# A change to a kernel

A Trainium2 kernel in Tile. Each change is traced through the code before it is run; then its result is given, and at the end why.

## The inputs

From the reference program:

~~~python
D_MODEL = 1024
BATCH = 1
SEQ = 2048
DEPTH = 1
CHUNK = 64
D_MIX = 2 * D_MODEL
SSD_WIDTH = D_MIX // 2
SSD_HEAD_DIM = 64
SSD_HEADS = SSD_WIDTH // SSD_HEAD_DIM
SSD_GROUPS = 2
SSD_STATE = 128
SSD_CONV = 4
SSD_XBC = SSD_WIDTH + 2 * SSD_GROUPS * SSD_STATE
ML_WIDTH = D_MIX - SSD_WIDTH
ML_HEADS = 8
ML_HEAD_DIM = ML_WIDTH // ML_HEADS
ML_CONV = 4
IN_COLS = (SSD_WIDTH + SSD_XBC + SSD_HEADS) + (4 * ML_WIDTH + 2 * ML_HEADS)
MOE_GROUPS = 4
EXPERTS_PER_GROUP = 8
N_EXPERTS = MOE_GROUPS * EXPERTS_PER_GROUP
TOP_K = 2
D_EXPERT = D_MODEL // 2
EPS = 1e-6
STAB_INIT = -1e30
kernel_name = "hybrid_ssd_mlstm_hiermoe_block"
_drawn_inputs = setup_inputs
def setup_inputs(seed: int = 0) -> dict:
    key = jax.random.key(seed)
    ks = jax.random.split(key, 26)
    nrm = lambda k, s, sc: jax.random.normal(k, s, jnp.float32) * sc
    dt0 = jnp.exp(jax.random.uniform(ks[6], (DEPTH, SSD_HEADS), jnp.float32, math.log(1e-3), math.log(1e-1)))
    return {
        "x": jax.random.normal(ks[0], (BATCH, SEQ, D_MODEL), jnp.float32),
        "norm1_w": 1.0 + nrm(ks[1], (DEPTH, D_MODEL), 0.02),
        "w_in": nrm(ks[2], (DEPTH, D_MODEL, IN_COLS), D_MODEL ** -0.5),
        "ssd_conv_w": nrm(ks[3], (DEPTH, SSD_CONV, SSD_XBC), SSD_CONV ** -0.5),
        "ssd_conv_b": nrm(ks[4], (DEPTH, SSD_XBC), 0.02),
        "ssd_dt_bias": dt0 + jnp.log(-jnp.expm1(-dt0)),
        "ssd_a_log": jnp.log(jax.random.uniform(ks[5], (DEPTH, SSD_HEADS), jnp.float32, 1.0, 16.0)),
        "ssd_d": 1.0 + nrm(ks[7], (DEPTH, SSD_HEADS), 0.1),
        "ssd_norm_w": 1.0 + nrm(ks[8], (DEPTH, SSD_WIDTH), 0.02),
        "ml_conv_w": nrm(ks[9], (DEPTH, ML_CONV, 2 * ML_WIDTH), ML_CONV ** -0.5),
        "ml_conv_b": nrm(ks[10], (DEPTH, 2 * ML_WIDTH), 0.02),
        "ml_i_bias": nrm(ks[11], (DEPTH, ML_HEADS), 0.1),
        "ml_f_bias": 3.0 + 3.0 * jax.random.uniform(ks[12], (DEPTH, ML_HEADS), jnp.float32),
        "ml_norm_w": 1.0 + nrm(ks[13], (DEPTH, ML_WIDTH), 0.02),
        "w_out": nrm(ks[14], (DEPTH, D_MIX, D_MODEL), D_MIX ** -0.5),
        "norm2_w": 1.0 + nrm(ks[15], (DEPTH, D_MODEL), 0.02),
        "router_g_w": nrm(ks[16], (DEPTH, D_MODEL, MOE_GROUPS), D_MODEL ** -0.5),
        "router_g_b": nrm(ks[17], (DEPTH, MOE_GROUPS), 0.01),
        "router_e_w": nrm(ks[18], (DEPTH, D_MODEL, N_EXPERTS), D_MODEL ** -0.5),
        "router_e_b": nrm(ks[19], (DEPTH, N_EXPERTS), 0.01),
        "exp_w_gate": nrm(ks[20], (DEPTH, N_EXPERTS, D_MODEL, D_EXPERT), D_MODEL ** -0.5),
        "exp_w_up": nrm(ks[21], (DEPTH, N_EXPERTS, D_MODEL, D_EXPERT), D_MODEL ** -0.5),
        "exp_w_down": nrm(ks[22], (DEPTH, N_EXPERTS, D_EXPERT, D_MODEL), D_EXPERT ** -0.5),
        "norm_f_w": 1.0 + nrm(ks[23], (D_MODEL,), 0.02),
    }
def setup_inputs(seed=0):
    import zlib
    import numpy as np
    out = dict(_drawn_inputs(seed))
    spreads = {}
    factors = {'ssd_norm_w': 10.332,
     'ml_conv_b': 4.011,
     'ml_i_bias': 64.0,
     'ml_norm_w': 16.059,
     'router_g_b': 28.155,
     'router_e_b': 19.045,
     'norm_f_w': 8.469,
     'norm2_w': 4.923}
    for name, (base, spread) in spreads.items():
        noise = np.random.default_rng([zlib.crc32(name.encode()), seed]).standard_normal(out[name].shape)
        drawn = base * np.exp(spread * noise) if base else spread * noise
        out[name] = __import__('jax').numpy.asarray(drawn.astype(out[name].dtype))
    for name, factor in factors.items():
        out[name] = (out[name] * factor).astype(out[name].dtype)
    return out
~~~

## The kernel

This version passes the check below. Parts that the changes do not touch are left out, as marked.

~~~python
from contextlib import ExitStack
import concourse.bass as bass
import concourse.tile as tile
from concourse import mybir
from concourse._compat import with_exitstack
F32 = mybir.dt.float32
F32R = mybir.dt.float32r
I32 = mybir.dt.int32
U32 = mybir.dt.uint32
AF = mybir.ActivationFunctionType
OP = mybir.AluOpType
PSUM = bass.MemoryType.PSUM
DRAM = bass.MemoryType.DRAM
D = 1024
S = 2048
T = 512
NB = S // T
L = 128
NC = T // L
KD = D // 128
SH = 16
MH = 8
NE = 32
NG = 4
FE = 512
EPS = 1e-6
NEG = -1e30
Z0, X0, B0, DT0, Q0, K0, V0, O0, I0 = 0, 1024, 2048, 2560, 2576, 3600, 4624, 5648, 6672
KSCALE = 128 ** -0.5
RAW, WK, AHEAD, XG = 4, 26, 4, 1
FIRST = 10
WB = 5
def bc(ap, shape):
    return ap.to_broadcast(shape)
@with_exitstack
def hybrid_block_kernel(ctx, tc, x, norm1_w, w_in, ssd_conv_w, ssd_conv_b, ssd_dt_bias, ssd_a_log,
                        ssd_d, ssd_norm_w, ml_conv_w, ml_conv_b, ml_i_bias, ml_f_bias, ml_norm_w,
                        w_out, norm2_w, router_g_w, router_g_b, router_e_w, router_e_b,
                        exp_w_gate, exp_w_up, exp_w_down, norm_f_w, out, nblk=NB, dbg=None):
    nc = tc.nc
    V, A, G, PE = nc.vector, nc.scalar, nc.gpsimd, nc.tensor
    dbg = dbg or {}
    consts = ctx.enter_context(tc.tile_pool(name="consts", bufs=1))
    dram = ctx.enter_context(tc.tile_pool(name="dram", bufs=1, space=DRAM))
    x1d = dram.tile([S, D], F32, name="x1d")
    rx, mx = ExitStack(), ExitStack()
    rt = rx.enter_context(tc.tile_pool(name="rt", bufs=1, side="right"))
    ps_s = ctx.enter_context(tc.tile_pool(name="ps_s", bufs=2, space=PSUM))
    ps_y = ctx.enter_context(tc.tile_pool(name="ps_y", bufs=2, space=PSUM))
    pers = mx.enter_context(tc.tile_pool(name="pers", bufs=1))
    hp = mx.enter_context(tc.tile_pool(name="hp", bufs=2))
    ring = mx.enter_context(tc.tile_pool(name="ring", bufs=5))
    blk = mx.enter_context(tc.tile_pool(name="blk", bufs=1))
    gcol = mx.enter_context(tc.tile_pool(name="gcol", bufs=2))
    wp = mx.enter_context(tc.tile_pool(name="wp", bufs=2))
    tmp = mx.enter_context(tc.tile_pool(name="tmp", bufs=2))
    ps_acc = mx.enter_context(tc.tile_pool(name="ps_acc", bufs=4, space=PSUM))
    def sc(shape, name):
        return ps_s.tile(shape, F32, name=name, tag="sc")
    def x_load(b):
        xt = []
        for i in range(4):
            if i % 2 == 0:
                xi = ring.tile([128, 2, D], F32, name="xi", tag="ring")
            nc.sync.dma_start(xi[:, i % 2, :], x[b * T + i * 128:b * T + i * 128 + 128, :])
            xt.append(xi[:, i % 2, :])
        return xt
    x0 = x_load(0)
    it = tmp.tile([128, 128], I32, name="it", tag="ta")
    G.iota(it, pattern=[[1, 128]], base=0, channel_multiplier=-1)
    ident = consts.tile([128, 128], F32, name="ident")
    V.tensor_scalar(ident, it, 0.0, None, op0=OP.is_equal)
    tri = consts.tile([128, 128], F32, name="tri")
    V.tensor_scalar(tri, it, 0.0, None, op0=OP.is_ge)
    neg = consts.tile([128, 128], F32, name="neg")
    V.tensor_scalar(neg, tri, 1.0, -NEG, op0=OP.subtract, op1=OP.mult)
    ones = consts.tile([128, 128], F32, name="ones")
    V.memset(ones, 1.0)
    selA = consts.tile([128, 24], F32R, name="selA")
    V.tensor_tensor(selA[:, 0:16], ident[:, 0:16], ident[:, 32:48], op=OP.add)
    V.tensor_tensor(selA[:, 16:24], ident[:, 64:72], ident[:, 96:104], op=OP.add)
    selB = consts.tile([64, 8], F32R, name="selB")
    V.tensor_tensor(selB, ident[0:64, 0:8], ident[0:64, 32:40], op=OP.add)
    tris = consts.tile([128, 128], F32, name="tris")
    V.tensor_scalar(tris, it, 0.0, None, op0=OP.is_gt)
    eio = consts.tile([128, NE], F32, name="eio")
    G.iota(eio, pattern=[[1, NE]], base=0, channel_multiplier=0, allow_small_or_imprecise_dtypes=True)
    gio = consts.tile([128, NE], F32, name="gio")
    G.iota(gio, pattern=[[1, NG], [0, NE // NG]], base=0, channel_multiplier=0,
           allow_small_or_imprecise_dtypes=True)
    tio = consts.tile([128, S // 128], F32, name="tio")
    G.iota(tio, pattern=[[128, S // 128]], base=0, channel_multiplier=1, allow_small_or_imprecise_dtypes=True)
    lst = dram.tile([NE * S, 8], I32, name="lst")
    ohs = consts.tile([128, NE], F32, name="ohs")
    V.memset(ohs, 0.0)
    cnt = consts.tile([1, NE + 1], I32, name="cnt")
    pcol = consts.tile([128, 172], F32, name="pcol")
    gb = consts.tile([128, 32], F32, name="gb")
    coef = consts.tile([128, 24], F32, name="coef")
    dco = consts.tile([128, SH], F32, name="dco")
    wg = consts.tile([128, KD, 64], F32R, name="wg")
    selg = consts.tile([64, 32], F32, name="selg")
    V.tensor_tensor(selg, ident[0:64, 0:32], ident[0:64, 32:64], op=OP.add)
    wr = consts.tile([128, KD, 36], F32, name="wr")
    rb = consts.tile([128, 36], F32, name="rb")
    CW_S, CW_M, CB_S, CB_M, N1, NS, NM, N2 = 0, 48, 112, 124, 140, 148, 156, 164
    if True:
        rows = tmp.tile([128, 2, 128], F32, name="rows", tag="th")
        V.memset(rows, 0.0)
        def prow(at, src, n):
            r, j = at % 124, at // 124
            G.dma_start(rows[r:r + n, j, :], src)
# ... lines 113 to 120 left out
        for j, w in ((0, 124), (1, 48)):
            pp = sc([128, 128], "pp")
            PE.transpose(pp[:, :w], rows[:w, j, :], ident[:w, :w])
            V.tensor_copy(pcol[:, j * 124:j * 124 + w], pp[:, :w])
        V.tensor_scalar(pcol[:, 0:N1], pcol[:, 0:N1], 0.5, None, op0=OP.mult)
        V.tensor_scalar(pcol[:, NM:NM + 8], pcol[:, NM:NM + 8], 0.5, None, op0=OP.mult)
        def brow(dst, src):
            nc.sync.dma_start(dst, src.to_broadcast([128, src.shape[1]]))
# ... lines 129 to 136 left out
        wgr = tmp.tile([128, KD, 32], F32, name="wgr", tag="cacc")
        w3 = w_in.rearrange("(k p) c -> p k c", p=128)
        nc.sync.dma_start(wgr[:, :, 0:16], w3[:, :, DT0:DT0 + 16])
        nc.sync.dma_start(wgr[:, :, 16:32], w3[:, :, I0:I0 + 16])
        for k in range(KD):
            n1 = pcol[:, N1 + k:N1 + k + 1]
            A.activation(wg[:, k, 0:32], wgr[:, k, :], AF.Copy, scale=n1)
# ... lines 144 to 148 left out
        nc.sync.dma_start(wr[:, :, 32:36], router_g_w.rearrange("(k p) c -> p k c", p=128))
        for k in range(KD):
            V.tensor_scalar(wr[:, k, :], wr[:, k, :], pcol[:, N2 + k:N2 + k + 1], None, op0=OP.mult)
    def rsqrt(pool, o, v, n):
        s = pool.tile([128, n], I32, name="rs_i", tag="rs_i", bufs=2)
        V.tensor_scalar(s, v.bitcast(I32), 1, None, op0=OP.arith_shift_right)
        V.tensor_scalar(s, s, -1.0, float(0x5F3759DF), op0=OP.mult, op1=OP.add)
        r = s.bitcast(F32)
        t = pool.tile([128, n], F32, name="rs_t", tag="rs_t", bufs=2)
        for i in range(3):
            V.tensor_tensor(t, r, r, op=OP.mult)
            V.scalar_tensor_tensor(t, t, -0.5, v, op0=OP.mult, op1=OP.mult)
            V.scalar_tensor_tensor(o, t, 1.5, r, op0=OP.add, op1=OP.mult)
            r = o
    hist = pers.tile([128, 28, 3], F32, name="hist")
    G.memset(hist, 0.0)
    st = pers.tile([128, 2, T], F32, name="st")
    G.memset(st, 0.0)
    cst = pers.tile([128, MH, 129], F32, name="cst")
    G.memset(cst, 0.0)
    mlast = pers.tile([8, 1], F32, name="mlast")
    V.memset(mlast, NEG)
    zro = tmp.tile([128, T], F32, name="zro", tag="th")
    V.memset(zro, 0.0)
    br1 = pers.tile([128, T], F32R, name="br1")
    V.tensor_copy(br1, zro)
    br2 = pers.tile([64, T], F32R, name="br2")
    V.tensor_copy(br2, zro[0:64])
    def split(hi, lo, src, w=None):
        if w is None:
            A.copy(hi, src)
            V.tensor_tensor(lo, src, hi.bitcast(F32), op=OP.subtract)
        else:
            A.activation(hi, src, AF.Copy, scale=w)
            V.scalar_tensor_tensor(lo, src, w, hi.bitcast(F32), op0=OP.mult, op1=OP.subtract)
    def wpieces(w, r0, nk, c0, scale=None):
        for kp in range(nk // 2):
            raw = wp.tile([128, 2, T], F32, name="raw", tag="raw")
            a = r0 + kp * 256
            nc.sync.dma_start(raw, w[a:a + 256, c0:c0 + T].rearrange("(k p) c -> p k c", p=128))
            for k in range(2):
                hi = wp.tile([128, T], F32R, name="whi", tag="whi", bufs=WB)
                lo = wp.tile([128, T], F32R, name="wlo", tag="wlo", bufs=WB)
                sw = None if scale is None else pcol[:, scale + 2 * kp + k:scale + 2 * kp + k + 1]
                split(hi, lo, raw[:, k, :], sw)
                yield 2 * kp + k, hi, lo
    def accs():
        return [ps_acc.tile([128, T], F32, name="acc", tag="acc") for _ in range(4)]
    def product(kind, w, r0, nk, c0, src, scale=None):
        acc = accs()
        ps = wpieces(w, r0, nk, c0, scale)
        for k0 in range(0, nk, 2):
            two = [next(ps), next(ps)]
            for i in range(4):
                s = slice(i * 128, i * 128 + 128)
                for k, whi, wlo in two:
                    shi, slo = src(k)
                    for n, (a, b) in enumerate(((shi, whi), (slo, whi), (shi, wlo))):
                        f = k == 0 and n == 0
                        e = k == nk - 1 and n == 2
                        if kind == "c":
                            PE.matmul(acc[i], b[:, s], a, start=f, stop=e)
                        else:
                            PE.matmul(acc[i], a[:, s], b, start=f, stop=e)
        return acc
    def conv(ps, ct, dest):
        n, cw, c, b = (12, CW_S, ct, CB_S + ct) if ct < 12 else (16, CW_M, ct - 12, CB_M + ct - 12)
        w = [pcol[:, cw + k * n + c:cw + k * n + c + 1] for k in range(4)]
        raw = tmp.tile([128, T + 3], F32, name="craw", tag="craw")
        G.tensor_copy(raw[:, 0:3], hist[:, ct, :])
        A.copy(raw[:, 3:], ps)
        h = G.tensor_copy(hist[:, ct, :], raw[:, T:T + 3])
        if todo:
            with tc.issue_after(h.ins):
                enlist(*todo.pop(0))
        a = tmp.tile([128, T], F32, name="cacc", tag="cacc")
        A.activation(a, ps, AF.Identity, bias=pcol[:, b:b + 1], scale=w[3])
        for k in range(3):
            V.scalar_tensor_tensor(a, raw[:, k:k + T], w[k], a, op0=OP.mult, op1=OP.add)
        t = tmp.tile([128, T], F32, name="cth", tag="th")
        A.activation(t, a, AF.Tanh)
        V.scalar_tensor_tensor(dest, t, 1.0, a, op0=OP.add, op1=OP.mult)
    def h_prep(xt):
        ssq = gcol.tile([128, 4, 2], F32, name="ssq")
        sst = gcol.tile([128, 4], F32, name="sst")
        rst = gcol.tile([128, 4], F32, name="rst")
        hs = [[hp.tile([128, 4, T], F32R, name=n, tag=n) for n in ("hh", "hl")] for q in range(2)]
        for i in range(4):
            junk = tmp.tile([128, T], F32, name="junk", tag="th")
            for n in range(2):
                A.activation(junk, xt[i][:, n * T:n * T + T], AF.Square, accum_out=ssq[:, i, n:n + 1])
        V.tensor_tensor(sst, ssq[:, :, 0], ssq[:, :, 1], op=OP.add)
        V.tensor_scalar(sst, sst, 1.0 / D, EPS, op0=OP.mult, op1=OP.add)
        rsqrt(gcol, rst, sst, 4)
        for i in range(4):
# ... lines 244 to 247 left out
            for q in range(2):
                tp = sc([128, 4, 128], "tp")
                for k in range(4):
                    kk = 4 * q + k
                    PE.transpose(tp[:, k, :], xt[i][:, kk * 128:kk * 128 + 128], ident)
                hh, hl = (a[:, :, i * 128:i * 128 + 128] for a in hs[q])
                split(hh, hl, tp)
        return [(hs[k // 4][0][:, k % 4, :], hs[k // 4][1][:, k % 4, :]) for k in range(KD)]
    def gates1(hs):
        gp = ps_y.tile([64, T], F32, name="gp", tag="py")
        for k in range(KD):
            for n in range(2):
                PE.matmul(gp, wg[:, k, :], hs[k][n], start=k + n == 0, stop=k + n == KD)
        gs = tmp.tile([64, T], F32, name="gs", tag="cacc")
        A.copy(gs, gp)
# ... lines 263 to 265 left out
        gg = gcol.tile([128, NC, 32], F32, name="gg")
        V.tensor_tensor(gg, gt, bc(gb[:, None, :], [128, NC, 32]), op=OP.add)
        sa = rt.tile([128, NC, 24], F32, name="sa")
        V.tensor_copy(sa[:, :, 0:16], gg[:, :, 0:16])
        V.tensor_scalar(sa[:, :, 16:24], gg[:, :, 24:32], -1.0, None, op0=OP.mult)
        sy = rt.tile([128, NC, 24], F32, name="sy")
        V.scalar_tensor_tensor(sy, sa, -1.0, sa, op0=OP.mult, op1=OP.max)
        A.activation(sy, sy, AF.Exp, scale=-1.0)
        sd = rt.tile([128, NC, 24], F32, name="sd")
        V.tensor_scalar(sd, sy, 2.0, None, op0=OP.add)
        V.reciprocal(sd, sd)
        V.tensor_tensor(sy, sy, sd, op=OP.mult)
        V.tensor_tensor(sd, sy, sy, op=OP.mult)
        sq = rt.tile([128, NC, 24], F32, name="sq")
        V.tensor_scalar(sq, sd, 1.0 / 17, None, op0=OP.mult)
        for d in (15, 13, 11, 9, 7, 5, 3):
            V.scalar_tensor_tensor(sq, sq, 1.0 / d, sd, op0=OP.add, op1=OP.mult)
        V.scalar_tensor_tensor(sq, sq, 1.0, sy, op0=OP.add, op1=OP.mult)
        V.tensor_scalar(sa, sa, 0.0, None, op0=OP.max)
        dt = gcol.tile([128, NC, 24], F32, name="dt")
        V.scalar_tensor_tensor(dt, sq, 2.0, sa, op0=OP.mult, op1=OP.add)
        ad = gcol.tile([128, NC, 24], F32, name="ad")
        V.tensor_tensor(ad, dt, bc(coef[:, None, :], [128, NC, 24]), op=OP.mult)
        return gg, dt, ad
    def gates2(gg, dt, ad):
        cp = sc([128, 2, NC * 24], "cp")
# ... lines 292 to 294 left out
        cs = gcol.tile([128, 2, NC, 24], F32, name="cs")
        V.tensor_copy(cs.rearrange("p t c h -> p t (c h)"), cp)
        cum, tot = cs[:, 0], cs[:, 1]
        eacs = gcol.tile([128, NC, SH], F32, name="eacs")
        A.activation(eacs, cum[:, :, 0:16], AF.Exp)
        etot = gcol.tile([128, NC, SH], F32, name="etot")
        A.activation(etot, tot[:, :, 0:16], AF.Exp)
        dec = gcol.tile([128, NC, SH], F32, name="dec")
        V.tensor_tensor(dec, tot[:, :, 0:16], cum[:, :, 0:16], op=OP.subtract)
        A.activation(dec, dec, AF.Exp)
        vs = gcol.tile([128, NC, MH], F32, name="vs")
        V.tensor_tensor(vs, gg[:, :, 16:24], cum[:, :, 16:24], op=OP.subtract)
        def to_rows(src, n, name):
            r = sc([n, T], name)
            for c in range(NC):
                PE.transpose(r[:, c * L:c * L + L], src[:, c, :], ident)
            return r
        def split_rows(dst, at, n, src):
            A.copy(dst[at:at + n], src)
            V.tensor_tensor(dst[at + 32:at + 32 + n], src, dst[at:at + n].bitcast(F32), op=OP.subtract)
        split_rows(br1, 0, 16, to_rows(cum[:, :, 0:16], 16, "ra"))
        lf = tmp.tile([8, T], F32, name="lf", tag="cacc")
        A.copy(lf, to_rows(ad[:, :, 16:24], 8, "rl"))
        mr = tmp.tile([8, T + 1], F32, name="mr", tag="craw")
# ... lines 319 to 321 left out
        ur = tmp.tile([8, T], F32, name="ur", tag="cacc")
        V.tensor_tensor(ur, to_rows(cum[:, :, 16:24], 8, "rf"), mr[:, 1:], op=OP.subtract)
        ir = tmp.tile([8, T], F32, name="ir", tag="cacc")
# ... lines 325 to 332 left out
        enm = gcol.tile([128, NC, MH], F32, name="enm")
        V.tensor_scalar(enm, mc, -1.0, 88.0, op0=OP.mult, op1=OP.min)
        A.activation(enm, enm, AF.Exp)
        return dt, cum, eacs, etot, dec, vs, enm
    def route_half(n, x1, r, alloc):
        if n == 0:
            r["s2"] = rt.tile([128, 4, 2], F32, name="s2")
            r["l0"] = rt.tile([128, 4, 36], F32, name="l0")
        pl = ps_y.tile([128, 4, 36], F32, name="pl", tag="py")
        for i in range(4):
            junk = alloc([128, T], F32, name="junk", tag="th")
            A.activation(junk, x1[:, i, n * T:n * T + T], AF.Square, accum_out=r["s2"][:, i, n:n + 1])
            tp = sc([128, 4, 128], "tr")
            for k in range(4):
# ... lines 347 to 355 left out
    def route(b, r):
        sq = rt.tile([128, 4], F32, name="rsq")
        lg = rt.tile([128, 4, 40], F32, name="lg")
        V.memset(lg[:, :, 36:40], NEG)
        r2 = rt.tile([128, 4], F32, name="r2")
        V.tensor_tensor(sq, r["s2"][:, :, 0], r["s2"][:, :, 1], op=OP.add)
        V.tensor_scalar(sq, sq, 1.0 / D, EPS, op0=OP.mult, op1=OP.add)
        rsqrt(rt, r2, sq, 4)
        V.tensor_tensor(lg[:, :, 0:36], r["l0"], bc(r2[:, :, None], [128, 4, 36]), op=OP.mult)
        V.tensor_tensor(lg[:, :, 0:36], lg[:, :, 0:36], bc(rb[:, None, :], [128, 4, 36]), op=OP.add)
        mx8 = rt.tile([128, 4, 8], F32, name="mx8")
        ix8 = rt.tile([128, 4, 8], U32, name="ix8")
# ... lines 368 to 370 left out
        gi = rt.tile([128, 4], F32, name="gi")
        V.tensor_copy(gi, ix8[:, :, 0])
        ge = rt.tile([128, 4, 4], F32, name="ge")
        V.tensor_tensor(ge, lg[:, :, 32:36], bc(mx8[:, :, 0:1], [128, 4, 4]), op=OP.subtract)
        A.activation(ge, ge, AF.Exp)
        pg = rt.tile([128, 4], F32, name="pg")
        V.tensor_reduce(pg, ge, axis=mybir.AxisListType.X, op=OP.add)
        V.reciprocal(pg, pg)
        em = rt.tile([128, 4, NE], F32, name="em", tag="em")
        V.tensor_tensor(em, bc(gio[:, None, :], [128, 4, NE]), bc(gi[:, :, None], [128, 4, NE]), op=OP.is_equal)
# ... lines 381 to 385 left out
        ei = rt.tile([128, 4, 2], F32, name="ei")
        V.tensor_copy(ei, ix8[:, :, 0:2])
        gt = rt.tile([128, 4, 2], F32, name="gates")
        ex = rt.tile([128, 4], F32, name="ex")
        V.tensor_tensor(ex, mx8[:, :, 1], mx8[:, :, 0], op=OP.subtract)
        A.activation(ex, ex, AF.Exp)
        sm = rt.tile([128, 4], F32, name="sm")
        V.tensor_scalar(sm, ex, 1.0, None, op0=OP.add)
        V.reciprocal(sm, sm)
        V.tensor_tensor(gt[:, :, 0], sm, pg, op=OP.mult)
        V.tensor_tensor(gt[:, :, 1], gt[:, :, 0], ex, op=OP.mult)
        oh = rt.tile([128, 2, 4, NE], F32, name="oh")
# ... lines 398 to 400 left out
        ob = rt.tile([128, 4, NE], F32, name="ob", tag="em")
        V.tensor_tensor(ob, oh[:, 0], oh[:, 1], op=OP.add)
        pre = rt.tile([128, 5, NE], F32, name="pre")
# ... lines 404 to 411 left out
        rk = rt.tile([128, 4, 2], F32, name="rk")
        for n in range(2):
            V.tensor_tensor(oh[:, n], oh[:, n], pr, op=OP.mult)
            V.tensor_reduce(rk[:, :, n], oh[:, n], axis=mybir.AxisListType.X, op=OP.add)
        sl = rt.tile([128, 4, 2], I32, name="sl")
        V.scalar_tensor_tensor(sl, ei, float(S), rk, op0=OP.mult, op1=OP.add)
        tk = tio[:, 4 * b:4 * b + 4]
        key = rt.tile([128, 4, 2], F32, name="key")
        V.tensor_scalar(key, rk, 256.0, float(NE), op0=OP.is_ge, op1=OP.mult)
        V.tensor_tensor(key, key, ei, op=OP.add)
        en = rt.tile([128, 4, 2, 8], I32, name="ent")
        G.memset(en, 0)
        ef = en.bitcast(F32)
        V.tensor_tensor(ef[:, :, 0, 4], key[:, :, 0], key[:, :, 1], op=OP.is_gt)
        V.tensor_tensor(ef[:, :, 1, 4], key[:, :, 0], key[:, :, 1], op=OP.is_lt)
        V.tensor_copy(ef[:, :, 0, 5], ef[:, :, 1, 4])
        last = V.tensor_copy(ef[:, :, 1, 5], ef[:, :, 0, 4])
        V.tensor_copy(en[:, :, :, 0], bc(tk[:, :, None], [128, 4, 2]))
        V.tensor_copy(ef[:, :, :, 2], gt)
        V.tensor_copy(ef[:, :, :, 3], bc(r2[:, :, None], [128, 4, 2]))
        if b == nblk - 1:
            pc = sc([1, NE], "pcnt")
            PE.matmul(pc, ones[:, 0:1], ohs, start=True, stop=True)
            V.tensor_scalar(cnt[:, 0:NE], pc, 127.0, None, op0=OP.add)
            V.tensor_reduce(cnt[:, NE:], cnt[:, 0:NE], axis=mybir.AxisListType.X, op=OP.max)
            V.tensor_scalar(cnt, cnt, 7, None, op0=OP.arith_shift_right)
        return last, en, sl
    def enlist(en, sl, i, n):
        d = G.indirect_dma_start(out=lst, out_offset=bass.IndirectOffsetOnAxis(ap=sl[:, i, n:n + 1], axis=0),
                                 in_=en[:, i, n, :], in_offset=None)
        for o in scat[1:]:
            tc.declare_no_dep(d.ins, o.ins, reason="other entries")
        after(d, scat[:1])
        scat.append(d)
    def after(d, ds):
        for o in ds:
            tc.add_manual_dep(d.ins, o.ins.name, mybir.DependencyInfo(
                mybir.DependencyClass.Sync, mybir.DependencyReason.DATA), reason="the lists")
    scat, todo = [], []
    def moe(x1, rs):
        me = ExitStack()
        wr_ = me.enter_context(tc.tile_pool(name="m_raw", bufs=RAW, reuse_waits="tile"))
        wk = me.enter_context(tc.tile_pool(name="m_w", bufs=WK, reuse_waits="tile"))
        pa = me.enter_context(tc.tile_pool(name="m_pa", bufs=4, space=PSUM, reuse_waits="tile"))
        def take(it, n):
            return [next(it) for _ in range(n)]
        def pieces(e):
            def piece(raw, col, sub):
                hi = wk.tile([128, T], F32R, name="hi", tag="hi")
                lo = wk.tile([128, T], F32R, name="lo", tag="lo")
                if col is not None:
                    w = pcol[:, N2 + col:N2 + col + 1]
                    A.activation(hi, raw, AF.Copy, scale=w)
                    V.scalar_tensor_tensor(lo, raw, w, hi.bitcast(F32), op0=OP.mult, op1=OP.subtract)
                else:
                    A.copy(hi, raw)
                    sub.tensor_tensor(lo, raw, hi.bitcast(F32), op=OP.subtract)
                return hi, lo
            def src(w):
                return w[e] if isinstance(e, int) else w[bass.ds(e, 1)].rearrange("o r c -> (o r) c")
            for kp in range(KD // 2):
                two = []
                for w in (exp_w_gate, exp_w_up):
                    raw = wr_.tile([128, 2, T], F32, name="mraw", tag="mraw")
                    nc.sync.dma_start(raw, src(w)[kp * 256:kp * 256 + 256, :].rearrange("(k p) c -> p k c", p=128))
                    two.append(raw)
                for k in range(2):
                    for r in two:
                        yield piece(r[:, k, :], 2 * kp + k, V)
            for f in range(4):
                raw = wr_.tile([128, 2, T], F32, name="mraw", tag="mraw")
                nc.sync.dma_start(raw, src(exp_w_down)[f * 128:f * 128 + 128, :].rearrange("p (n c) -> p n c", n=2))
                for n in range(2):
                    yield piece(raw[:, n, :], None, (V, G)[n])
        with tc.tile_pool(name="m_r", bufs=2, side="right", reuse_waits="tile") as mr:
            route_half(1, x1, rs, mr.tile)
            last, en, sl = route(nblk - 1, rs)
            for i in range(4):
                for n in range(2):
                    enlist(en, sl, i, n)
        it = pieces(0)
        with tc.issue_after(last.ins):
            w = take(it, FIRST)
        rx.close()
        mp = me.enter_context(tc.tile_pool(name="m_x", bufs=2, reuse_waits="tile"))
        nf = mp.tile([128, D], F32, name="nf", bufs=1)
        nc.sync.dma_start(nf, norm_f_w.to_broadcast([128, D]))
        xgs = [[mp.tile([128, D], F32, name="xg%d%d" % (i, t), bufs=1) for t in range(2)] for i in range(XG)]
        pvs = [mp.tile([128, D], F32, name="pv%d" % t, bufs=1) for t in range(2)]
        for t in [a for two in xgs for a in two] + pvs:
            V.memset(t, 0.0)
        def gather(dst, src, en):
            G.indirect_dma_start(out=dst, out_offset=None, in_=src,
                                 in_offset=bass.IndirectOffsetOnAxis(ap=en[:, 0:1], axis=0),
                                 bounds_check=S - 1, oob_is_err=False)
        def tsplit(src, n, name, bufs):
            hi = mp.tile([128, n, 128], F32R, name=name + "h", bufs=bufs)
            lo = mp.tile([128, n, 128], F32R, name=name + "l", bufs=bufs)
            for q in range(n // 4):
                p = sc([128, 4, 128], "mt")
                for k in range(4):
                    PE.transpose(p[:, k, :], src[:, (4 * q + k) * 128:(4 * q + k) * 128 + 128], ident)
                split(hi[:, 4 * q:4 * q + 4, :], lo[:, 4 * q:4 * q + 4, :], p)
            return hi, lo
        def fetch(ats, xg):
            r = []
            for at, g in zip(ats, xg):
                en = mp.tile([128, 8], I32, name="en", bufs=8)
                after(nc.sync.dma_start(en, lst[at, :]), scat)
                gather(g, x1d, en)
                r.append((en, g))
            return r
        def turn(xs):
            return [(en, *tsplit(g, KD, "x", 4)) for en, g in xs]
        def up(w, xs):
            ps = [[pa.tile([128, T], F32, name=n, tag="pa") for n in ("pg", "pu")] for _ in xs]
            for k in range(KD):
                for (en, xh, xl), pp in zip(xs, ps):
                    for p, (wh, wl) in zip(pp, (w[2 * k], w[2 * k + 1])):
                        for n, (a, ww) in enumerate(((xh, wh), (xl, wh), (xh, wl))):
                            PE.matmul(p, a[:, k, :], ww, start=k == 0 and n == 0, stop=k == KD - 1 and n == 2)
            hs = []
            for (en, xh, xl), (pg, pu) in zip(xs, ps):
                rs = en.bitcast(F32)[:, 3:4]
                sg = mp.tile([128, T], F32, name="sg", bufs=2)
                A.activation(sg, pg, AF.Silu, scale=rs)
                h = mp.tile([128, T], F32, name="h", bufs=2)
                V.scalar_tensor_tensor(h, pu, rs, sg, op0=OP.mult, op1=OP.mult)
                hs.append((en, h))
            return hs
        def down(w, hs):
            m = len(hs)
            sq = mp.tile([128, m], F32, name="sq%d" % m)
            for t, (en, h) in enumerate(hs):
                gather(pvs[t], out, en)
            for t, (en, h) in enumerate(hs):
                pv = pvs[t]
                hh, hl = tsplit(h, 4, "h", 2)
                for n in range(2):
                    py = ps_y.tile([128, T], F32, name="pyd", tag="py")
                    for f in range(4):
                        wh, wl = w[16 + 2 * f + n]
                        for i, (a, ww) in enumerate(((hh, wh), (hl, wh), (hh, wl))):
                            PE.matmul(py, a[:, f, :], ww, start=f == 0 and i == 0, stop=f == 3 and i == 2)
                    s = slice(n * T, n * T + T)
                    V.scalar_tensor_tensor(pv[:, s], py, en.bitcast(F32)[:, 2:3], pv[:, s], op0=OP.mult, op1=OP.add)
                o = mp.tile([128, D], F32, name="o", bufs=2)
                A.activation(o, pv, AF.Square, accum_out=sq[:, t:t + 1])
            V.tensor_scalar(sq, sq, 1.0 / D, EPS, op0=OP.mult, op1=OP.add)
            r = mp.tile([128, m], F32, name="r%d" % m)
            rsqrt(mp, r, sq, m)
            for t, (en, h) in enumerate(hs):
                ef = en.bitcast(F32)
                V.tensor_scalar(r[:, t:t + 1], r[:, t:t + 1], ef[:, 4:5], ef[:, 5:6], op0=OP.mult, op1=OP.add)
                o = mp.tile([128, D], F32, name="o", bufs=2)
                A.activation(o, nf, AF.Identity, scale=ef[:, 4:5], bias=ef[:, 5:6])
                V.scalar_tensor_tensor(o, pvs[t], r[:, t:t + 1], o, op0=OP.mult, op1=OP.mult)
                G.indirect_dma_start(out=out, out_offset=bass.IndirectOffsetOnAxis(ap=en[:, 0:1], axis=0),
                                     in_=o, in_offset=None, bounds_check=S - 1, oob_is_err=False)
        def rows(e):
            return [slice(e * S + t * 128, e * S + t * 128 + 128) for t in range(2)]
        late = None
        xs = turn(fetch(rows(0), xgs[0]))
        w += list(it)
        it = iter(())
        for e in range(NE):
            more = e + 1 < NE
            w += list(it)
            if more:
                xn = fetch(rows(e + 1), xgs[(e + 1) % XG])
            if more:
                xn = turn(xn)
            hs = up(w, xs)
            if more:
                xs = xn
            if late:
                down(*late)
            late = (w, hs)
            if more:
                it = pieces(e + 1)
                w = take(it, AHEAD)
        down(*late)
        nmax = nc.values_load(cnt[0:1, NE:NE + 1], min_val=0, max_val=S // 128)
        with tc.If(nmax > 2):
            for e in range(NE):
                nt = nc.values_load(cnt[0:1, e:e + 1], min_val=0, max_val=S // 128)
                with tc.If(nt > 2):
                    w = list(pieces(e))
                    with tc.For_i(2, nt, 1) as t:
                        down(w, up(w, turn(fetch([bass.ds(t * 128 + e * S, 128)], xgs[0][:1]))))
        me.close()
    hs = h_prep(x0)
    gate = gates2(*gates1(hs))
    for b in range(nblk):
        t0 = b * T
        dt, cum, eacs, etot, dec, vs, enm = gate
        def hsrc(k, hs=hs):
            return hs[k]
        acc = product("c", w_in, 0, KD, B0, hsrc, N1)
        bn, ct, cbm = [], [], []
        bt = []
        for j in range(4):
            g = j % 2
            if j < 2:
                t = tmp.tile([128, T], F32, name="bt", tag="m", bufs=3)
                bt.append(t)
            else:
                t = blk.tile([128, T], F32, name="ct%d" % g)
                ct.append(t)
            conv(acc[j], 8 + j, t)
        for g in range(2):
            p = sc([128, NC, 128], "tb")
            for c in range(NC):
                PE.transpose(p[:, c, :], bt[g][:, c * L:c * L + L], ident)
            t = blk.tile([128, NC, 128], F32, name="bn%d" % g)
            A.copy(t, p)
            bn.append(t)
            p = sc([128, NC, L], "cb")
            for c in range(NC):
                s = slice(c * L, c * L + L)
                PE.matmul(p[:, c, :], bt[g][:, s], ct[g][:, s], start=True, stop=True)
            t = blk.tile([128, NC, L], F32, name="cbm%d" % g)
            V.tensor_tensor(t, p, bc(tri[:, None, :], [128, NC, L]), op=OP.mult)
            cbm.append(t)
        def ssd_x(g):
            acc = product("c", w_in, 0, KD, X0 + g * T, hsrc, N1)
            xs = ring.tile([128, NC, T], F32, name="xs", tag="ring")
            for j in range(4):
                xc = tmp.tile([128, T], F32, name="xc", tag="m", bufs=3)
                conv(acc[j], 4 * g + j, xc)
                p = sc([128, NC, 128], "tx")
                for c in range(NC):
                    PE.transpose(p[:, c, :], xc[:, c * L:c * L + L], ident)
                A.copy(xs[:, :, j * 128:j * 128 + 128], p)
            return xs
        def v64(ap):
            return ap.rearrange("p (h d) -> p h d", d=64)
        def h64(ap):
            return bc(ap[:, :, None], [128, 8, 64])
        def ssd_scan(g, xs):
            hg = slice(8 * g, 8 * g + 8)
            for half in range(2):
                py = [ps_y.tile([128, T], F32, name="py", tag="py") for _ in range(2)]
                xd = []
                for ci in range(2):
                    c = 2 * half + ci
                    t = tmp.tile([128, T], F32, name="xd", tag="ta")
                    G.tensor_tensor(v64(t), v64(xs[:, c, :]), h64(dt[:, c, hg]), op=OP.mult)
                    xd.append(t)
                for q in range(4):
                    ar = sc([128, 2, 2, L], "ar")
                    sg = tmp.tile([128, 2, 2, L], F32, name="sg", tag="sg")
# ... lines 664 to 672 left out
                    m = tmp.tile([128, 2, 2, L], F32, name="m", tag="m", bufs=3)
# ... lines 674 to 676 left out
                    for j in range(2):
                        s = slice((2 * q + j) * 64, (2 * q + j) * 64 + 64)
                        for ci in range(2):
                            PE.matmul(py[ci][:, s], m[:, j, ci], xd[ci][:, s], start=True, stop=True)
                for ci in range(2):
                    c = 2 * half + ci
                    xe = tmp.tile([128, T], F32, name="xe", tag="tb")
# ... lines 684 to 689 left out
                    y = tmp.tile([128, T], F32, name="y", tag="tb")
                    V.tensor_tensor(v64(y), v64(pi), h64(eacs[:, c, hg]), op=OP.mult)
                    V.tensor_tensor(st[:, g], st[:, g], pS, op=OP.add)
                    V.tensor_tensor(y, y, py[ci], op=OP.add)
                    G.tensor_tensor(v64(xs[:, c, :]), v64(xs[:, c, :]), h64(dco[:, hg]), op=OP.mult)
                    G.tensor_tensor(xs[:, c, :], xs[:, c, :], y, op=OP.add)
        def transposed(src, nw):
            mh = blk.tile([128, 4, T], F32R, name="mh")
            ml = blk.tile([128, 4, T], F32R, name="ml")
            for j in range(4):
                p = sc([128, NC, 128], "tm")
                for c in range(NC):
                    PE.transpose(p[:, c, :], src(c, j), ident)
                w = pcol[:, nw + j:nw + j + 1]
                pf = p.rearrange("p c l -> p (c l)")
                A.activation(mh[:, j], pf, AF.Copy, scale=w)
                V.scalar_tensor_tensor(ml[:, j], pf, w, mh[:, j].bitcast(F32), op0=OP.mult, op1=OP.subtract)
            return mh, ml
        x1 = rt.tile([128, 4, D], F32, name="x1")
        def out_quarter(u, mh, ml, halves=(0, 1)):
            for n in halves:
                acc = product("t", w_out, u * T, 4, n * T, lambda k: (mh[:, k], ml[:, k]))
                for i in range(4):
                    xo = x1[:, i, n * T:n * T + T]
                    V.tensor_tensor(xo, xo, acc[i], op=OP.add)
        def ssd_gate(g, xs):
            acc = product("t", w_in, 0, KD, Z0 + g * T, hsrc, N1)
            sy2 = gcol.tile([128, 4], F32, name="sy2")
            for i in range(4):
                t = tmp.tile([128, T], F32, name="zt", tag="th")
                A.activation(t, acc[i], AF.Tanh, scale=0.5)
                z = tmp.tile([128, T], F32, name="zz", tag="cacc")
                V.scalar_tensor_tensor(z, t, 1.0, acc[i], op0=OP.add, op1=OP.mult)
                V.tensor_tensor(xs[:, i, :], xs[:, i, :], z, op=OP.mult)
                A.activation(t, xs[:, i, :], AF.Square, accum_out=sy2[:, i:i + 1])
            V.tensor_scalar(sy2, sy2, 1.0 / T, 4.0 * EPS, op0=OP.mult, op1=OP.add)
            ry = gcol.tile([128, 4], F32, name="ry")
            rsqrt(gcol, ry, sy2, 4)
            for i in range(4):
                V.tensor_scalar(xs[:, i, :], xs[:, i, :], ry[:, i:i + 1], None, op0=OP.mult)
        def ssd_out(g, xs):
            mh, ml = transposed(lambda c, j: xs[:, c, j * 128:j * 128 + 128], NS + 4 * g)
            out_quarter(g, mh, ml)
        def ml_qk(c0, ct0, u):
            dst = ring.tile([128, 4, T], F32, name="qk", tag="ring")
            acc = product("c", w_in, 0, KD, c0 + u * T, hsrc, N1)
            for j in range(4):
                conv(acc[j], ct0 + 4 * u + j, dst[:, j])
            return dst
        def ml_v(u):
            v = ring.tile([128, NC, 4, 129], F32, name="v", tag="ring")
            G.memset(v[:, :, :, 128:129], 1.0)
            acc = product("t", w_in, 0, KD, V0 + u * T, hsrc, N1)
            for i in range(4):
                A.copy(v[:, i, :, 0:128], acc[i].rearrange("p (j d) -> p j d", d=128))
            return v
        def ml_scan(u, q, k, v):
            for j in range(4):
# ... lines 748 to 750 left out
                sg = tmp.tile([128, NC, L], F32, name="msg", tag="sg")
# ... lines 752 to 755 left out
                for c in range(NC):
                    s = slice(c * L, c * L + L)
                    PE.matmul(sp_[:, c], k[:, j, s], q[:, j, s], start=True, stop=True)
                m = tmp.tile([128, NC, L], F32, name="mm", tag="m", bufs=3)
# ... lines 760 to 763 left out
                cc = tmp.tile([128, NC], F32, name="cc", tag="cc")
# ... lines 765 to 768 left out
                kn = tmp.tile([128, NC, 128], F32, name="kn", tag="ta")
                A.copy(kn, tk)
                vw = tmp.tile([128, NC, 129], F32, name="vw", tag="tb")
                V.scalar_tensor_tensor(vw, v[:, :, j, :], KSCALE, bc(sg[:, :, L - 1:L], [128, NC, 129]),
                                       op0=OP.mult, op1=OP.mult)
                for c in range(NC):
                    s = slice(c * L, c * L + L)
                    if c % 2 == 0:
                        pn = ps_y.tile([128, 2, 129], F32, name="pn", tag="py")
# ... lines 778 to 784 left out
            dn = gcol.tile([128, NC, 4], F32, name="dn")
# ... lines 786 to 789 left out
            mv = gcol.tile([128, NC, 4, 2], F32, name="mv")
            for c in range(NC):
                for j in range(4):
                    s6 = gcol.tile([128, 6], F32, name="s6", bufs=4)
                    V.bn_stats(s6, v[:, c, j, 0:128])
                    V.bn_aggr(mv[:, c, j, :], s6)
            va = gcol.tile([128, NC, 4], F32, name="va")
# ... lines 797 to 799 left out
            rs = gcol.tile([128, NC, 4], F32, name="rs")
# ... lines 801 to 806 left out
        def ml_gate(u, v):
            acc = product("t", w_in, 0, KD, O0 + u * T, hsrc, N1)
            for i in range(4):
                t = tmp.tile([128, T], F32, name="ot", tag="th")
                A.activation(t, acc[i], AF.Tanh, scale=0.5)
                V.scalar_tensor_tensor(v[:, i, :, 0:128], t.rearrange("p (j d) -> p j d", d=128), 1.0,
                                       v[:, i, :, 0:128], op0=OP.add, op1=OP.mult)
        def ml_out(u, v):
            return transposed(lambda c, j: v[:, c, j, 0:128], NM + 4 * u)
        if b == 0:
            pad = tmp.tile([128, 32, 8], I32, name="pad", tag="th")
# ... lines 818 to 829 left out
        ssd_out(0, xs0)
        k0 = ml_qk(K0, 20, 0)
        ssd_out(1, xs1)
        v0 = ml_v(0)
        ml_scan(0, q0, k0, v0)
        q1 = ml_qk(Q0, 12, 1)
        k1 = ml_qk(K0, 20, 1)
# ... lines 837 to 844 left out
        if more:
            hs = h_prep(xt)
        if more:
            g1 = gates1(hs)
        m1 = ml_out(1, v1)
        out_quarter(3, *m1, halves=(0,))
# ... lines 851 to 861 left out
        if more:
            _, en, sl = route(b, rs)
            todo += [(en, sl, i, n) for i in range(4) for n in range(2)]
    mx.close()
    moe(x1, rs)
_INS = ["x", "norm1_w", "w_in", "ssd_conv_w", "ssd_conv_b", "ssd_dt_bias", "ssd_a_log", "ssd_d", "ssd_norm_w",
# ... lines 868 to 870 left out
def kernel(**inputs):
# ... lines 872 to 876 left out
    for name in _INS:
# ... lines 878 to 881 left out
        args.append(nc.dram_tensor(f"in_{name}_dram", a.shape, mybir.dt.from_np(a.dtype), kind="ExternalInput").ap())
    args.append(nc.dram_tensor("out_0_dram", (S, D), F32, kind="ExternalOutput").ap())
    with tile.TileContext(nc) as tc:
        hybrid_block_kernel(tc, *args)
    r = _run(nc, [arrays], core_ids=[0])
    return _np.asarray(r.results[0]["out_0_dram"]).reshape(1, S, D)
~~~

## The check

Each version is built for the chip and then run in the instruction-level simulator with its race detector on. The run must end, and the outputs must be finite and agree with the reference within bounds. A version can fail by a data race, a semaphore race, a deadlock, NaN or inf, wrong values, a read of memory that it has not written, or a refusal by the build. The simulator fills memory that was never written with NaN and refuses most reads of bytes that still belong to an earlier tile. Tile gives a tile its slot at its first write; tiles of one tag take their slots in the order in which the code first writes them, while other ready work may be reordered; a deadlock over slots is found when the kernel is built.

## Change 1, to the kernel above

~~~diff
--- before.py
+++ after.py
@@ -28,6 +28,7 @@
 Z0, X0, B0, DT0, Q0, K0, V0, O0, I0 = 0, 1024, 2048, 2560, 2576, 3600, 4624, 5648, 6672
 KSCALE = 128 ** -0.5
 RAW, WK, AHEAD, XG = 4, 26, 4, 1
+HALVES = 2
 FIRST = 10
 WB = 5
 def bc(ap, shape):
@@ -498,7 +499,9 @@
         nc.sync.dma_start(nf, norm_f_w.to_broadcast([128, D]))
         xgs = [[mp.tile([128, D], F32, name="xg%d%d" % (i, t), bufs=1) for t in range(2)] for i in range(XG)]
         pvs = [mp.tile([128, D], F32, name="pv%d" % t, bufs=1) for t in range(2)]
-        for t in [a for two in xgs for a in two] + pvs:
+        pas = [[pa.tile([128, T], F32, name="%s%d" % (n, t), bufs=1) for n in ("pg", "pu")] for t in range(2)]
+        pys = [ps_y.tile([128, T], F32, name="pyd%d" % t, tag="py") for t in range(2)]
+        for t in [a for two in xgs for a in two] + pvs + pas[1] + pys[1:]:
             V.memset(t, 0.0)
         def gather(dst, src, en):
             G.indirect_dma_start(out=dst, out_offset=None, in_=src,
@@ -523,13 +526,23 @@
             return r
         def turn(xs):
             return [(en, *tsplit(g, KD, "x", 4)) for en, g in xs]
-        def up(w, xs):
-            ps = [[pa.tile([128, T], F32, name=n, tag="pa") for n in ("pg", "pu")] for _ in xs]
-            for k in range(KD):
-                for (en, xh, xl), pp in zip(xs, ps):
-                    for p, (wh, wl) in zip(pp, (w[2 * k], w[2 * k + 1])):
+        def tiles(nt, body):
+            body(0)
+            if nt is not None:
+                with tc.If(nt > 1):
+                    body(1)
+        def length(e):
+            return nc.values_load(cnt[0:1, e:e + 1], engines=(mybir.EngineType.PE,), min_val=0, max_val=S // 128)
+        def up(w, xs, nt=None):
+            ps = pas[:len(xs)]
+            def products(k0, t):
+                en, xh, xl = xs[t]
+                for k in range(k0, k0 + KD // HALVES):
+                    for p, (wh, wl) in zip(ps[t], (w[2 * k], w[2 * k + 1])):
                         for n, (a, ww) in enumerate(((xh, wh), (xl, wh), (xh, wl))):
                             PE.matmul(p, a[:, k, :], ww, start=k == 0 and n == 0, stop=k == KD - 1 and n == 2)
+            for k0 in range(0, KD, KD // HALVES):
+                tiles(nt, lambda t: products(k0, t))
             hs = []
             for (en, xh, xl), (pg, pu) in zip(xs, ps):
                 rs = en.bitcast(F32)[:, 3:4]
@@ -539,24 +552,26 @@
                 V.scalar_tensor_tensor(h, pu, rs, sg, op0=OP.mult, op1=OP.mult)
                 hs.append((en, h))
             return hs
-        def down(w, hs):
+        def down(w, hs, nt=None):
             m = len(hs)
             sq = mp.tile([128, m], F32, name="sq%d" % m)
             for t, (en, h) in enumerate(hs):
                 gather(pvs[t], out, en)
-            for t, (en, h) in enumerate(hs):
-                pv = pvs[t]
-                hh, hl = tsplit(h, 4, "h", 2)
-                for n in range(2):
-                    py = ps_y.tile([128, T], F32, name="pyd", tag="py")
+            ht = [tsplit(h, 4, "h", 2) for en, h in hs]
+            for n in range(2):
+                def products(t):
+                    hh, hl = ht[t]
                     for f in range(4):
                         wh, wl = w[16 + 2 * f + n]
                         for i, (a, ww) in enumerate(((hh, wh), (hl, wh), (hh, wl))):
-                            PE.matmul(py, a[:, f, :], ww, start=f == 0 and i == 0, stop=f == 3 and i == 2)
-                    s = slice(n * T, n * T + T)
-                    V.scalar_tensor_tensor(pv[:, s], py, en.bitcast(F32)[:, 2:3], pv[:, s], op0=OP.mult, op1=OP.add)
+                            PE.matmul(pys[t], a[:, f, :], ww, start=f == 0 and i == 0, stop=f == 3 and i == 2)
+                tiles(nt, products)
+                for t, (en, h) in enumerate(hs):
+                    pv = pvs[t][:, n * T:n * T + T]
+                    V.scalar_tensor_tensor(pv, pys[t], en.bitcast(F32)[:, 2:3], pv, op0=OP.mult, op1=OP.add)
+            for t in range(m):
                 o = mp.tile([128, D], F32, name="o", bufs=2)
-                A.activation(o, pv, AF.Square, accum_out=sq[:, t:t + 1])
+                A.activation(o, pvs[t], AF.Square, accum_out=sq[:, t:t + 1])
             V.tensor_scalar(sq, sq, 1.0 / D, EPS, op0=OP.mult, op1=OP.add)
             r = mp.tile([128, m], F32, name="r%d" % m)
             rsqrt(mp, r, sq, m)
@@ -581,12 +596,13 @@
                 xn = fetch(rows(e + 1), xgs[(e + 1) % XG])
             if more:
                 xn = turn(xn)
-            hs = up(w, xs)
+            nt = length(e)
+            hs = up(w, xs, nt)
             if more:
                 xs = xn
             if late:
                 down(*late)
-            late = (w, hs)
+            late = (w, hs, nt)
             if more:
                 it = pieces(e + 1)
                 w = take(it, AHEAD)
~~~

### Trace

1. The hunks, in the diff's order.
   - `HALVES = 2` is a new constant.
   - `pas` is four [128,512] F32 PSUM tiles in `m_pa`, `bufs=1`. `pys` is two tiles of tag `py` in `ps_y`. `pas[1]` and `pys[1]` join the memset list.
   - `tiles` and `length` are new: a `tc.If(nt > 1)` around the second body, and a load of `cnt[0:1, e:e+1]` into a PE register.
   - `up` uses `pas` in place of fresh `pa` tiles and does k in two halves.
   - `down` transposes both `h` tiles first, loops n outside t, writes `pys[t]`, and squares `pvs` afterwards.
   - The expert loop calls `length(e)` and carries `nt` in `late`.

2. PSUM banks. One [128,512] F32 tile is 2048 bytes, one bank. `ps_s` has 2, `ps_y` has 2, and `m_pa` has `pg0, pu0, pg1, pu1` at one each, so 4. The sum is 8 of 8. Would the names share one tag? The existing `xg%d%d` tiles with `bufs=1` are all live together and are told apart by name in the same way, so four names give four slots. `ps_acc` (4 banks) is closed by `mx.close()` before `m_pa` opens.

3. Tag `py`. Does anything else in `moe` need a `py` slot after `pys` takes both? `route_half` makes `pl` once, before the memsets, and its readers precede `route`. `down` no longer makes a `py` tile. First writes are `pys[1]` (memset), then `pys[0]` (matmul in the first `down`). Two slots serve two tiles with no third requester, so nothing waits for a release.

4. Operands. VectorE memset of PSUM in F32 is a 4-byte write, which the Trainium skill's page on PSUM allows. Each `scalar_tensor_tensor` has one tensor input in PSUM (`pu` or `pys[t]`) and the other in SBUF. Each matmul writes 512 F32 columns, one bank.

5. Accumulation over the halves. With KD=8 and HALVES=2, k0 is 0 then 4. Trip k0=0: t=0 does k=0..3, start at k=0, n=0; t=1 does the same inside the If. Trip k0=4: k=4..7, stop at k=7, n=2. Between the halves of `pg0` come matmuls into `pu0`, `pg1`, `pu1` and perhaps `down` or transposes. Could one clear the bits of `pg0`? A start clears only its own bank, and every tile has its own. In the product order, k, then p, then n, `pg0` still gets 24 matmuls and `pu0` 24. Both Ifs of one `up` test the same `nt`, so a start is never taken without its stop.

6. The skipped branch. If `nt` is 0 or 1, `pas[1]` holds zeros from the memset or the sums of an earlier expert. Who wrote them before `A.activation(sg, pg, ...)` reads? The memset covers the first expert, even with `nt`=1, so no NaN comes from unwritten PSUM. In `down`, `pys[1]` is covered likewise. The tile-0 banks `pas[0]` and `pys[0]` lack a memset but `body(0)` is unconditional.

7. Do stale values reach `out`? `cnt` is (count + 127) >> 7. Count 128 gives 1, count 129 gives 2, so `nt > 1` is exactly the case in which rows 128..255 of the list hold an entry. Otherwise all 128 entries of tile 1 are padding. The padding contents are in left-out lines; gather and scatter both carry `bounds_check=S - 1, oob_is_err=False`, which is how padded rows already stay out of `out`. Rows are independent per partition, so a stale row touches only its own partition of `pvs[1]`. Stale sums are finite, and the scale factors are the padded entry's, as they were for the stale `xg` rows.

8. Partial tiles. For count 200, `nt`=2 and both bodies run; rows past 72 of tile 1 are padding. Middle and last experts, e=15 and e=31, follow the same lines; `late` for e=31 goes to the last `down(*late)` with three members, matching `down(w, hs, nt=None)`. `down` of expert e receives the `nt` of e, since the tuple is made after `up`.

9. The register. `cnt` is written in `route` when `b == nblk - 1`, and `moe` calls `route(nblk - 1, rs)` before the loop, so the bytes are there under that name. Only PE has the value, and both bodies hold only `PE.matmul`. `hh`, `hl`, `xh`, `xl`, the weights and the PSUM tiles are all first written outside the If, so no slot is taken inside. At most two counts are live.

10. Weight slots with the Ifs. Each expert has 24 pieces and there are 26 slots. At e=1, `w += list(it)` asks for the rest of the 24 while pieces 16..23 of expert 0 wait for `down(0)`: 8 + 18 = 26, so pieces 18..23 of expert 1 wait until `down(0)`, which the code writes after the Ifs of `up(1)`. Would this lock? The Ifs need only pieces 0..15, which fit. An If is one scheduling unit, and ready work around it may still be reordered, so the unit needs only its own operands. `down(0)` needs expert 0's pieces and `h`, not the late pieces of expert 1. It would lock if an If forced every earlier-written instruction out first on every engine. The printed code does not show such a barrier, and the value lives on PE alone.

11. `h` has 2 buffers: h(1) waits for the transposes of h(0) in `down(0)`. Its products into `pas` are done by then, and `up(2)` waits for the reads of `pas`. `down(0)` does not wait on h(1). The chain ends. `tsplit(h, 4, "h", 2)` now holds two pairs at once, exactly two slots each of `hh` and `hl`. `xh` and `xl` hold two experts by two tiles, 4 of 4. `o` is written and released in turn.

12. `down` order. n=0: products t=0, t=1, then both `pv` halves are updated; n=1 rewrites `pys[t]` after those reads, a tracked dependency. The bank is shared over n, so PE waits for V, with no overlap. `products` closes over n but is called in the same trip. The squares come after both halves. Gathers into `pvs` still come first, after the previous scatter reads.

13. The rare path calls `up(w, xs)` with one tile and `nt=None`: `pas[:1]`, `body(0)` only, and `pys[0]` in `down`. Its product order and indices are unchanged.

14. Weighing. No certain fault was found. The riskiest access is the read of `pas[1]` and `pys[1]` after a skipped branch, closed by `+ pas[1] + pys[1:]` in the memset list. The remaining doubt is the 26-slot weight ring around the Ifs in step 10, a possible lock at build. The forecast is a pass.

Verdict before the run: it passes the check (chance of passing: 73 in 100).

### Result

The version passed the check.

## Why change 1 passed

A near version read memory that it had not written, or went out of bounds:

~~~text
RuntimeError: Attempt to read data for psum tensor pg_18545 (id: 1050) accessed memory that's potentially conflicting with
  - acc_18033 (line 197, id: 1031)
~~~

From that version to this one:

~~~diff
--- before.py
+++ after.py
@@ -500,5 +500,7 @@
         xgs = [[mp.tile([128, D], F32, name="xg%d%d" % (i, t), bufs=1) for t in range(2)] for i in range(XG)]
         pvs = [mp.tile([128, D], F32, name="pv%d" % t, bufs=1) for t in range(2)]
-        for t in [a for two in xgs for a in two] + pvs:
+        pas = [[pa.tile([128, T], F32, name="%s%d" % (n, t), bufs=1) for n in ("pg", "pu")] for t in range(2)]
+        pys = [ps_y.tile([128, T], F32, name="pyd%d" % t, tag="py") for t in range(2)]
+        for t in [a for two in xgs for a in two] + pvs + pas[1] + pys[1:]:
             V.memset(t, 0.0)
         def gather(dst, src, en):
@@ -533,5 +535,5 @@
             return nc.values_load(cnt[0:1, e:e + 1], engines=(mybir.EngineType.PE,), min_val=0, max_val=S // 128)
         def up(w, xs, nt=None):
-            ps = [[pa.tile([128, T], F32, name=n, tag="pa") for n in ("pg", "pu")] for _ in xs]
+            ps = pas[:len(xs)]
             def products(k0, t):
                 en, xh, xl = xs[t]
@@ -558,5 +560,4 @@
             ht = [tsplit(h, 4, "h", 2) for en, h in hs]
             for n in range(2):
-                py = [ps_y.tile([128, T], F32, name="pyd", tag="py") for _ in hs]
                 def products(t):
                     hh, hl = ht[t]
@@ -564,9 +565,9 @@
                         wh, wl = w[16 + 2 * f + n]
                         for i, (a, ww) in enumerate(((hh, wh), (hl, wh), (hh, wl))):
-                            PE.matmul(py[t], a[:, f, :], ww, start=f == 0 and i == 0, stop=f == 3 and i == 2)
+                            PE.matmul(pys[t], a[:, f, :], ww, start=f == 0 and i == 0, stop=f == 3 and i == 2)
                 tiles(nt, products)
                 for t, (en, h) in enumerate(hs):
                     pv = pvs[t][:, n * T:n * T + T]
-                    V.scalar_tensor_tensor(pv, py[t], en.bitcast(F32)[:, 2:3], pv, op0=OP.mult, op1=OP.add)
+                    V.scalar_tensor_tensor(pv, pys[t], en.bitcast(F32)[:, 2:3], pv, op0=OP.mult, op1=OP.add)
             for t in range(m):
                 o = mp.tile([128, D], F32, name="o", bufs=2)
~~~

The easiest place to break is a PSUM read after the branch `with tc.If(nt > 1):` is skipped. In `up` the readers `A.activation(sg, pg, AF.Silu, scale=rs)` and `V.scalar_tensor_tensor(h, pu, ...)` run for both tiles regardless of the branch.

In the near version each `up` made fresh tiles under `tag="pa"`. With a count of 0 or 1, tile 1's `pg` was never written, and its read met bytes still belonging to `acc`, a tile of the closed `ps_acc`. The message names that pair; that the `pg` is tile 1's of an expert with a skipped body follows, since `body(0)` always runs and writes all of tile 0's.

This version makes `pas` and `pys` once and adds `pas[1] + pys[1:]` to the memset loop. A skipped body then leaves zeros or an earlier expert's finite sums in the same tile. `py[1]` in `down` had the same gap in the near version; its run stopped at `pg`, so that read is not run.

The stale rows are all padding: 128 tokens give a count of 1 and 129 give 2. They stay in their own partitions, and the bounded scatter is meant to drop them. The rule, that most reads must not hit unwritten or foreign bytes, is the checker's; the message shows the foreign case.

On a chip. No chip run of this version is shown, and a pass in the simulator leaves that open.

The trace in hindsight. The forecast was right. Step 6 decided it: the memset covers the tile-1 banks, while `body(0)` always writes tile 0.

Step 3's "nothing waits for a release" is false: `ps_y` has 2 slots, earlier held by `pl` and other `py` tiles, so the first writes of `pys` wait for those once.

On step 12's "after the previous scatter reads": the scatter reads `o`; `pvs` is last read by the VectorE operation that writes `o`.

Step 7 leans on padding in left-out lines, and steps 2 and 10 on guesses about tags and If scheduling. The pass settles four `pas` slots and no lock in the 26-slot ring (8 + 18 = 26) in this build.

To carry over. When writes move under a runtime branch but their readers stay outside it, check that the same tile, not a fresh one of a shared tag, is written before the first read, and that the rows left stale are discarded.
